# A change to a kernel

A Trainium2 kernel in Tile. Each change is traced through the code before it is run; then its result is given, and at the end why.

## The inputs

From the reference program:

~~~python
D_MODEL = 2048
BATCH = 1
SEQ = 512
DEPTH = 1
N_META = 16
SB_HEADS = 8
SB_HEAD_DIM = D_MODEL // 16
SB_WIDTH = SB_HEADS * SB_HEAD_DIM
POOL_WINDOWS = (2, 4, 8, 16)
POOL_GROUPS = len(POOL_WINDOWS)
POOL_WIDTH = D_MODEL // 2
POOL_GROUP_DIM = POOL_WIDTH // POOL_GROUPS
Q_BLOCK = 128
RMS_EPS = 1e-6
IN_SIZES = (SB_WIDTH, SB_WIDTH, SB_WIDTH, SB_WIDTH, POOL_WIDTH, POOL_WIDTH, D_MODEL, D_MODEL)
IN_COLS = sum(IN_SIZES)
DEPTH_2 = 2
MIX_WIDTH = D_MODEL
EPS = 1e-6
BLOCK = 128
NEG = -1e30
SWA_WIDTH = MIX_WIDTH // 2
SWA_HEAD_DIM = 64
SWA_Q_HEADS = SWA_WIDTH // SWA_HEAD_DIM
SWA_KV_HEADS = 2
SWA_GROUP = SWA_Q_HEADS // SWA_KV_HEADS
WINDOW = 128
MLA_WIDTH = MIX_WIDTH - SWA_WIDTH
MLA_V_DIM = 128
MLA_HEADS = MLA_WIDTH // MLA_V_DIM
MLA_NOPE_DIM = 128
MLA_ROPE_DIM = 64
MLA_QK_DIM = MLA_NOPE_DIM + MLA_ROPE_DIM
Q_LORA_RANK = 384
KV_LORA_RANK = 256
ROPE_THETA = 10000.0
A_Q = SWA_Q_HEADS * SWA_HEAD_DIM
A_KV = SWA_KV_HEADS * SWA_HEAD_DIM
A_GATE = SWA_WIDTH
def setup_inputs(seed=0):
    out = dict(first_inputs(seed))
    for name, value in second_inputs(seed + 1).items():
        if name != "x":
            out[name + "_2"] = value
    return out
def setup_inputs(seed=0):
    import zlib
    import numpy as np
    out = dict(_drawn_inputs(seed))
    spreads = {}
    factors = {'meta_tokens': 2.995,
     'norm_gain': 5.166,
     'attn_norm_g_2': 7.321,
     'swa_sinks_2': 29.784,
     'q_a_norm_g_2': 8.0,
     'kv_a_norm_g_2': 8.0,
     'final_norm_g_2': 8.096}
    for name, (base, spread) in spreads.items():
        noise = np.random.default_rng([zlib.crc32(name.encode()), seed]).standard_normal(out[name].shape)
        drawn = base * np.exp(spread * noise) if base else spread * noise
        out[name] = __import__('jax').numpy.asarray(drawn.astype(out[name].dtype))
    for name, factor in factors.items():
        out[name] = (out[name] * factor).astype(out[name].dtype)
    return out
~~~

## The kernel

This version passes the check below. Parts that the changes do not touch are left out, as marked.

~~~python
import numpy as np
import concourse.bass as bass
import concourse.tile as tile
from concourse import mybir
F32 = mybir.dt.float32
F32R = mybir.dt.float32r
AF = mybir.ActivationFunctionType
ALU = mybir.AluOpType
AX = mybir.AxisListType
PSUM = bass.MemoryType.PSUM
DRAM = bass.MemoryType.DRAM
P = 128
D = 2048
KT = D // P
S = 512
META = 16
NT = S + META
EPS = 1e-6
UW = NT
CH = 1024
STAGE_BUFS = 3
H_BUFS = 3
L_BUFS = 3
AHEAD = 2
U_BUFS = 74
SIDE_BANKS = 5
STEP = 2500
C_ID, C_TRI, C_MASK, C_D, C_COS, C_SIN, C_END = 0, 128, 256, 384, 1152, 1664, 2176
V_NG, V_FG, V_G0, V_G1, V_FG2, V_PS, V_QA, V_KV, V_SK, V_END = 0, 16, 32, 48, 64, 80, 88, 94, 98, 130
ZC0 = [0, 112, 240, 368, 496]
ZW = [512, 400, 272, 144, 16]
ZN = [128, 128, 128, 128, 16]
def mmcost(n):
    return max(108.0, 216.0 * n / 512)
class Unit:
    def __init__(self, chunks, body):
        self.chunks = chunks
        self.body = body
class K:
    def __init__(self, nc, tc, ins, out):
        self.nc, self.tc, self.i, self.out = nc, tc, ins, out
        self.clock = 0.0
        self.gens = []
        self.side_live = 0
        self.hold = None
        self.held = []
    def U(self, name, dt=F32):
        return self.up.tile([P, UW], dt, tag="u", name=name)
    def UR(self, name):
        return self.U(name, F32R)
    def small(self, name):
        return self.smp.tile([P, 4], F32, tag="sm", name=name)
    def bank(self, name):
        return self.pp.tile([P, 512], F32, tag="b", name=name)
    def side_bank(self, name):
        self.side_live += 1
        return self.bank(name)
    def done(self, n=1):
        self.side_live -= n
    def start(self, gen, ready=0.0):
        g = [gen, self.clock + ready, 0, False]
        self.gens.append(g)
        return g
    def advance(self, g):
        try:
            cost, delay, need = next(g[0])
            self.clock += cost
            g[1] = self.clock + delay
            g[2] = need
        except StopIteration:
            g[3] = True
            self.gens.remove(g)
    def poll(self):
        for g in list(self.gens):
            if g[1] <= self.clock and self.side_live + g[2] <= SIDE_BANKS:
                self.advance(g)
        if self.held and self.hold[3]:
            self.release()
    def need(self, *gs):
        for g in gs:
            while not g[3]:
                if self.side_live + g[2] > SIDE_BANKS:
                    others = [x for x in self.gens if x is not g]
                    self.advance(others[0])
                else:
                    self.advance(g)
    def run(self, plan):
        self.chunks = [c for u in plan if isinstance(u, Unit) for c in u.chunks]
        self.ci = self.si = self.di = 0
        self.staged, self.split_w = {}, {}
        for u in plan:
            if isinstance(u, Unit):
                for cost in u.body():
                    self.clock += cost
                    self.poll()
            else:
                u()
    def fetch(self, n):
        while self.di < min(n, len(self.chunks), self.si + STAGE_BUFS):
            ap = self.chunks[self.di]
            half = isinstance(ap, tuple)
            ap = ap[0] if half else ap
            w = ap.shape[-1]
            t = self.wp.tile([P, CH], F32, tag="ws", bufs=STAGE_BUFS, name="ws")
            cuts = [0, 256, w] if self.di == 0 else [0, w]
            for a, b in zip(cuts, cuts[1:]):
                self.nc.sync.dma_start(t[:, a:b], ap[:, a:b])
            self.staged[self.di] = (t, w, half)
            self.di += 1
    def ahead(self, n):
        n = min(n, len(self.chunks))
        while self.si < n:
            self.fetch(self.si + 1)
            t, w, half = self.staged.pop(self.si)
            h = self.wp.tile([P, CH], F32R, tag="wh", bufs=H_BUFS, name="wh")
            if half:
                h3 = h.rearrange("p (k c) -> p k c", c=P)
                t3 = t[:, :w].rearrange("p (k c) -> p k c", c=64)
                self.nc.scalar.copy(h3[:, :, :64], t3)
                self.nc.vector.tensor_tensor(h3[:, :, 64:], t3, h3[:, :, :64].bitcast(F32), ALU.subtract)
                self.split_w[self.si] = (h, None)
                self.si += 1
                continue
            l = self.wp.tile([P, CH], F32R, tag="wl", bufs=L_BUFS, name="wl")
            cuts = [0, 256, w] if self.si == 0 else [0, w]
            for a, b in zip(cuts, cuts[1:]):
                self.nc.scalar.copy(h[:, a:b], t[:, a:b])
                self.nc.vector.tensor_tensor(l[:, a:b], t[:, a:b], h[:, a:b].bitcast(F32), ALU.subtract)
                if self.si == 0 and a == 0:
                    self.first()
            self.split_w[self.si] = (h, l)
            self.si += 1
    def chunk(self):
        self.ahead(self.ci + 1 + AHEAD)
        self.fetch(len(self.chunks))
        w = self.split_w.pop(self.ci)
        self.ci += 1
        return w
    def mm3(self, out, a, b, start, stop, skip=False):
        (ah, al), (bh, bl) = a, b
        mm = self.nc.tensor.matmul
        mm(out, ah, bh, start=start, stop=False, skip_group_check=skip)
        mm(out, ah, bl, start=False, stop=False, skip_group_check=skip)
        mm(out, al, bh, start=False, stop=stop, skip_group_check=skip)
    def low(self, l, src, h, eng=None):
        (eng or self.nc.vector).tensor_tensor(l, src, h.bitcast(F32), ALU.subtract)
    def split(self, h, l, src, eng=None):
        self.nc.scalar.copy(h, src)
        self.low(l, src, h, eng)
    def gemm(self, chunk, kts, rhs, outs, first, last, off=0, m=P, stride=None):
        st = stride or m
        wh, wl = chunk
        for n, kt in enumerate(kts):
            sl = slice(off + n * st, off + n * st + m)
            xh, xl = rhs[kt]
            a, z = first and n == 0, last and n == len(kts) - 1
            mm = self.nc.tensor.matmul
            for w, x, s, e in ((wh, xh, a, False), (wh, xl, False, False), (wl, xh, False, z)):
                for ps, lo, hi in outs:
                    mm(ps, w[:, sl], x[:, lo:hi], start=s, stop=e)
            if n % 2 == 1 or n == len(kts) - 1:
                yield (2 if n % 2 else 1) * 3 * sum(mmcost(hi - lo) for _, lo, hi in outs)
    def evacuate(self, f, b):
        if self.hold is not None and not self.hold[3]:
            self.held.append((f, b))
            if sum(len(x) if isinstance(x, list) else 1 for _, x in self.held) >= 6:
                self.release()
        else:
            f(b)
    def release(self):
        self.need(self.hold)
        self.hold = None
        for f, b in self.held:
            f(b)
        self.held.clear()
    def unit(self, src, rhs, evac, ntok=S, lo=0, kts=None, pre=None):
        nk = src.shape[-1] // P
        kts = kts or list(range(nk))
        chunks = [src[:, c:min(c + CH, nk * P)] for c in range(0, nk * P, CH)]
        def body():
            if pre:
                pre()
            if ntok <= 512:
                b = self.bank("pm")
                outs = [(b[:, :ntok], lo, lo + ntok)]
            else:
                h = ntok // 2
                b = [self.bank("pm"), self.bank("pm2")]
                outs = [(b[0][:, :h], lo, lo + h), (b[1][:, :h], lo + h, lo + ntok)]
            for c in range(len(chunks)):
                w = self.chunk()
                yield from self.gemm(w, kts[c * 8:c * 8 + 8], rhs, outs, c == 0, c == len(chunks) - 1)
            self.evacuate(evac, b)
        return Unit(chunks, body)
    def pair_unit(self, srcs, rhs, evacs, lo=0):
        chunks = [s[:, c * CH:c * CH + CH] for c in range(2) for s in srcs]
        def body():
            bs = [self.bank("pm") for _ in srcs]
            for c in range(2):
                for n, b in enumerate(bs):
                    w = self.chunk()
                    yield from self.gemm(w, list(range(c * 8, c * 8 + 8)), rhs, [(b[:, :S], lo, lo + S)], c == 0, c == 1)
                    if c == 1:
                        self.evacuate(evacs[n], b)
        return Unit(chunks, body)
    def rsqrt(self, ms, out, n, cost=0):
        nc = self.nc
        y = self.U("rsy")
        t = self.U("rst")
        nc.scalar.activation(y[:, :n], ms[:, :n], AF.Ln)
        nc.scalar.activation(y[:, :n], y[:, :n], AF.Exp, scale=-0.5)
        yield cost, 2500, 0
        nc.vector.tensor_tensor(t[:, :n], y[:, :n], y[:, :n], ALU.mult)
        nc.vector.scalar_tensor_tensor(t[:, :n], t[:, :n], -0.5, ms[:, :n], ALU.mult, ALU.mult)
        nc.vector.scalar_tensor_tensor(out[:, :n], t[:, :n], 1.5, y[:, :n], ALU.add, ALU.mult)
    def colsum(self, accs, n, name, ones=None):
        accs = accs if isinstance(accs, list) else [accs]
        pcs = [(0, n)] if n <= 512 else [(0, n // 2), (n // 2, n)]
        r = []
        for a, b in pcs:
            ps = self.side_bank(name)
            for x, acc in enumerate(accs):
                self.nc.tensor.matmul(ps[:, :b - a], self.ones if ones is None else ones, acc[:, a:b], start=x == 0, stop=x == len(accs) - 1)
            r.append((ps, a, b))
        return r
    def rms_gen(self, acc, n, nfeat, out, delay=8000, fast=False):
        ones = None
        if not fast:
            yield 0, delay, 0
            acc, ones = self.halves(acc, n), self.trir[:, P:]
            delay = 2500
        yield 0, delay, 2
        ms = self.U("ms")
        for ps, a, b in self.colsum(acc, n, "pms", ones):
            sc = 1.0 / nfeat if fast else -1.0 / nfeat
            self.nc.vector.tensor_scalar(ms[:, a:b], ps[:, :b - a], sc, EPS, ALU.mult, ALU.add)
            self.done()
        yield from self.rsqrt(ms, out, n, (4 if fast else 2) * mmcost(n))
    def halves(self, acc, n):
        h, l = self.UR("ach"), self.UR("acl")
        self.split(h[:, :n], l[:, :n], acc[:, :n])
        return [h, l]
    def addto(self, acc, src, n, first):
        if first:
            self.nc.gpsimd.tensor_copy(acc[:, :n], src[:, :n])
        else:
            self.nc.gpsimd.tensor_tensor(acc[:, :n], acc[:, :n], src[:, :n], ALU.add)
    def sigmoid_of(self, p, n=S):
        nc = self.nc
        e = self.U("sg")
        nc.vector.tensor_scalar(e[:, :n], p, -80.0, None, ALU.max)
        nc.scalar.activation(e[:, :n], e[:, :n], AF.Exp, scale=-1.0)
        nc.scalar.activation(e[:, :n], e[:, :n], AF.Ln, bias=1.0)
        nc.scalar.activation(e[:, :n], e[:, :n], AF.Exp, scale=-1.0)
        return e
    def build(self):
        nc, tc, i = self.nc, self.tc, self.i
        with tc.tile_pool(name="cst", bufs=1) as cp, tc.tile_pool(name="wp", bufs=1, reuse_waits="tile") as self.wp, \
                tc.tile_pool(name="up", bufs=U_BUFS, reuse_waits="tile") as self.up, \
                tc.tile_pool(name="smp", bufs=16, reuse_waits="tile") as self.smp, \
                tc.tile_pool(name="pp", bufs=8, space=PSUM, reuse_waits="tile") as self.pp, \
                tc.tile_pool(name="dp", bufs=1, space=DRAM) as self.dp, tc.manual_schedule():
            nc.scalar.preload_act_table_set("natural_log_exp_and_others")
            self.vec = cp.tile([P, V_END], F32, name="vec")
            self.cst = cp.tile([P, C_END], F32, name="cst")
# ... lines 266 to 269 left out
            self.ones = cp.tile([P, P], F32, name="ones")
            nc.vector.memset(self.ones, 1.0)
            self.trir = cp.tile([P, 2 * P], F32R, name="trir")
            self.rsb = cp.tile([P, NT], F32, name="rsb")
            self.rsq = cp.tile([P, S], F32, name="rsq")
            self.rs1 = cp.tile([P, S], F32, name="rs1")
            self.v4 = [cp.tile([16, 2, P], F32R, name=f"v4_{n}") for n in range(2)]
            self.xs = [self.dp.tile([KT, P, S], F32, name=f"xs{n}") for n in range(2)]
# ... lines 278 to 281 left out
            self.run(plan)
    def vcol(self, base, n):
        return self.vec[:, base + n:base + n + 1]
    def block1(self, plan):
# ... lines 286 to 288 left out
        def load():
            acc = [self.U("acc0"), self.U("acc1")]
            xts = []
            for kt in range(KT):
                if kt in (1, 8, 12):
                    self.fetch((1, 8, 12).index(kt) + 1)
# ... lines 295 to 299 left out
            def scale_x():
                kt = len(self.X)
                xt = xts[kt]
                h, l = self.UR("xh"), self.UR("xl")
                g = self.vcol(V_NG, kt)
                nc.scalar.activation(h, xt, AF.Copy, scale=g)
                nc.vector.scalar_tensor_tensor(l, xt, g, h.bitcast(F32), ALU.mult, ALU.subtract)
                self.X.append((h, l))
            self.first = scale_x
            for n in range(3):
                self.ahead(n + 1)
                while len(self.X) < (8, 12, KT)[n]:
                    scale_x()
            def sums():
                nc.sync.dma_start(self.cst, i["cst"])
                for kt in range(KT):
                    sq = self.U("sq")
                    nc.scalar.activation(sq, xts[kt], AF.Square)
                    a, e = acc[kt % 2], (nc.gpsimd, nc.vector)[kt % 2]
                    if kt < 2:
                        e.tensor_copy(a, sq)
                    else:
                        e.tensor_tensor(a, a, sq, ALU.add)
                    if kt % 2:
                        yield 0, 1000, 0
                nc.scalar.copy(self.trir[:, :P], self.cst[:, C_TRI:C_TRI + P])
                nc.vector.tensor_scalar(self.trir[:, P:], self.ones, -1.0, None, ALU.mult)
                yield from self.rms_gen(acc, NT, D, self.rsb, 5000, True)
                nc.vector.tensor_scalar(self.rsq, self.rsb[:, META:], P ** -0.5, None, ALU.mult)
            self.hold = self.start(sums(), 15000)
        X = self.X
        hd = [dict() for _ in range(8)]
        self.oa = []
        def wt(n):
            return i["w_in"][n]
        def ev_gate(d, key):
            def f(b):
                p, gs = self.U("p"), self.U("gs")
                nc.vector.tensor_tensor(p[:, :S], b, self.rsb[:, META:], ALU.mult)
                e = self.sigmoid_of(p[:, :S])
                nc.gpsimd.tensor_tensor(gs[:, :S], p[:, :S], e[:, :S], ALU.mult)
                d[key] = gs
            return f
        def ev_q(d):
            def f(b):
                q, h, l = self.U("q"), self.UR("qh"), self.UR("ql")
                nc.vector.tensor_tensor(q[:, :S], b, self.rsq, ALU.mult)
                self.split(h[:, :S], l[:, :S], q[:, :S])
                d["q"] = (h, l)
            return f
        def full(b, name):
            t = self.U(name)
            h = NT // 2
            for n in range(2):
                nc.vector.tensor_tensor(t[:, n * h:n * h + h], b[n][:, :h], self.rsb[:, n * h:n * h + h], ALU.mult)
            return t
        def ev_k(d):
            def f(b):
                t, h, l = full(b, "k"), self.UR("kh"), self.UR("kl")
                self.split(h, l, t, nc.gpsimd)
                d["k"] = (h, l)
                self.start(self.stick(d))
            return f
        def ev_v(d):
            def f(b):
                d["v"] = full(b, "v")
            return f
        plan.append(load)
        for h in range(8):
            d = hd[h]
            d["n"] = h
            if h:
                plan.append(self.unit(wt(24 + h), X, ev_gate(d, "gs"), lo=META))
                plan.append(self.unit(wt(h), X, ev_q(d), lo=META))
            else:
                plan.append(self.pair_unit([wt(24), wt(0)], X, [ev_gate(d, "gs"), ev_q(d)], lo=META))
            plan.append(self.unit(wt(16 + h), X, ev_v(d), ntok=NT))
            plan.append(self.unit(wt(8 + h), X, ev_k(d), ntok=NT))
        merged = [None] * KT
        sm = {}
        def ev_m(n):
            def f(b):
                p = self.U("p")
                nc.vector.tensor_tensor(p[:, :S], b, self.rsb[:, META:], ALU.mult)
                sm[n] = self.sigmoid_of(p[:, :S])
            return f
        def ev_ya(n):
            def f(b):
                merged[n] = self.U("mg")
                nc.vector.tensor_tensor(merged[n][:, :S], b, sm.pop(n)[:, :S], ALU.mult)
            return f
        LAG = 4
        drain = lambda: self.need(*list(self.gens))
        for n in range(KT + LAG):
            if n < KT:
                plan.append(self.unit(wt(48 + n), X, ev_m(n), lo=META))
            if n == LAG - 1:
                plan.append(drain)
            if n >= LAG - 1 and n - LAG + 1 < KT:
                plan.append(self.unit(i["w_au"][n - LAG + 1], self.oa, ev_ya(n - LAG + 1)))
        self.op = []
        us, gps, ug = {}, {}, {}
        def ev_u(t):
            def f(b):
                u = full(b, "uf")
                g = t // 2
                w = 2 << g
                cur, k = u, 1
                while k < w:
                    nx = self.U("win")
                    lo = META - w + 2 * k
                    nc.gpsimd.tensor_tensor(nx[:, lo:], cur[:, lo:], cur[:, lo - k:NT - k], ALU.add)
                    cur, k = nx, 2 * k
                def rest():
                    yield 0, 1300 * (g + 1) + 500, 0
                    pl = self.U("pl")
                    nc.vector.scalar_tensor_tensor(pl[:, :S], cur[:, META:], 1.0 / w, u[:, META:], ALU.mult, ALU.subtract)
                    h, l = self.UR("plh"), self.UR("pll")
                    self.split(h[:, :S], l[:, :S], pl[:, :S])
                    us[t] = (h, l)
                ug[t] = self.start(rest())
            return f
        def mix(g):
            chunks = [i["w_pl"][g]]
            def body():
                w = self.chunk()
                self.need(ug.pop(2 * g), ug.pop(2 * g + 1))
                rhs = [us.pop(2 * g), us.pop(2 * g + 1)]
                for e in range(2):
                    b = self.bank("pm")
                    yield from self.gemm(w, [0, 1], rhs, [(b, 0, S)], True, True, off=e * P, stride=2 * P)
                    t = 2 * g + e
                    o, h, l = self.U("opf"), self.UR("oph"), self.UR("opl")
                    nc.vector.scalar_tensor_tensor(o[:, :S], b, self.vcol(V_PS, t), gps.pop(t)[:, :S], ALU.mult, ALU.mult)
                    self.split(h[:, :S], l[:, :S], o[:, :S])
                    self.op.append((h, l))
# ... lines 436 to 444 left out
        plan.append(self.unit(wt(64), X, ev_m(0), lo=META))
        plan.append(mix(3))
        ms = []
        def fold(n):
            t = merged[n]
            h, l = self.UR("mh"), self.UR("ml")
            self.split(h[:, :S], l[:, :S], t[:, :S], nc.gpsimd if n % 2 else None)
            ms.append((h, l))
            merged[n] = None
        def ev_yp(n):
            def f(b):
                t = self.U("yp")
                nc.vector.tensor_tensor(t[:, :S], b, sm.pop(n)[:, :S], ALU.mult)
                nc.gpsimd.tensor_tensor(merged[n][:, :S], merged[n][:, :S], t[:, :S], ALU.add)
                if n >= KT - 2:
                    self.need(st["fold"])
                    fold(n)
            return f
# ... lines 463 to 466 left out
        def start_fold():
            X.clear()
            def folds():
                for n in range(KT - 2):
                    fold(n)
                    yield 0, 600, 0
            st["fold"] = self.start(folds())
# ... lines 474 to 476 left out
        acc = {}
        def ev_out(n):
            def f(b):
                if n == 0:
                    self.op.clear()
                    acc[0], acc[1] = self.U("acc1"), self.U("acc2")
                xr, hs, fg = xres.pop(n), self.U("hs"), self.U("fgx")
                nc.vector.tensor_tensor(hs[:, :S], b, xr[:, :S], ALU.add)
                nc.scalar.activation(fg[:, :S], hs[:, :S], AF.Copy, scale=self.vcol(V_FG, n))
                nc.sync.dma_start(self.xs[0][n], fg[:, :S])
                h, l = self.UR("xh"), self.UR("xl")
                g = self.vcol(V_G0, n)
                nc.scalar.activation(h[:, :S], fg[:, :S], AF.Copy, scale=g)
                nc.vector.scalar_tensor_tensor(l[:, :S], fg[:, :S], g, h[:, :S].bitcast(F32), ALU.mult, ALU.subtract)
                for a, t in ((0, hs), (1, fg)):
                    sq = self.U("sq")
                    nc.scalar.activation(sq[:, :S], t[:, :S], AF.Square)
                    self.addto(acc[a], sq, S, n == 0)
                self.X.append((h, l))
            return f
        xres = {}
        def pre_x(n):
            def f():
                xres[n] = self.U("xr")
                nc.sync.dma_start(xres[n][:, :S], i["xT"][n][:, META:])
            return f
        for n in range(KT):
            plan.append(self.unit(i["w_out"][n], ms, ev_out(n), pre=pre_x(n)))
        def rms2():
            ms.clear()
            self.norm = self.hold = self.start(self.rms_both(acc))
        plan.append(rms2)
    def rms_both(self, acc):
        nc = self.nc
        yield 0, 6000, 0
# ... lines 512 to 528 left out
    def stick(self, d):
# ... lines 530 to 547 left out
        rest = [self.UR("sph"), self.UR("spl")], [self.UR("ah"), self.UR("al")], [self.UR("ch"), self.UR("cl")]
        off = {2: 0, 3: 272, 4: 416}
        def place(which, b):
            if b >= 2:
                return [t[:ZN[b], off[b]:off[b] + ZW[b]] for t in rest[which]]
            return [t[:, :ZW[b]] for t in (self.UR("sh"), self.UR("sl"))]
        def mask(t, b):
            dw = min(112 if b == 0 else P, ZW[b])
            base = META if b == 0 else 0
            nc.gpsimd.affine_select(t[:ZN[b], :dw], t[:ZN[b], :dw], [[1, dw]], ALU.is_gt, 0.0, base=base, channel_multiplier=-1)
        def scores(b):
            nb, w, c0 = ZN[b], ZW[b], ZC0[b]
            z[b] = self.side_bank("z")
            o = z[b][:nb, :w]
            ks, qs = slice(b * P, b * P + nb), slice(c0, S)
            self.mm3(o, (k[0][:, ks], k[1][:, ks]), (q[0][:, qs], q[1][:, qs]), True, True, True)
            a = spa[b] = self.U("spa")[:nb, :w]
            nc.scalar.activation(a, o, AF.Abs)
            nc.scalar.activation(a, a, AF.Exp, scale=-1.0)
            nc.scalar.activation(a, a, AF.Ln, bias=1.0)
            return 3 * mmcost(w)
        def soft(b):
            nb, w = ZN[b], ZW[b]
            s = spf[b] = spa.pop(b)
            nc.vector.scalar_tensor_tensor(s, z[b][:nb, :w], 0.0, s, ALU.max, ALU.add)
            mask(s, b)
            return 0
        def halves(b):
            s = spf[b]
            sp[b] = place(0, b)
            self.split(sp[b][0], sp[b][1], s, nc.gpsimd if b < 2 else None)
            if b == 4:
                cum[4] = sp[4]
            elif b:
                n2 = ZN[b + 1]
                nc.gpsimd.tensor_tensor(s[:n2, P:], s[:n2, P:], spf.pop(b + 1), ALU.add)
            return 0
        def later(b):
            cum[b] = place(2, b)
            self.split(cum[b][0], cum[b][1], spf[b])
            return 0
        def weights(b):
# ... lines 590 to 595 left out
            for t, b2, lhs in parts:
                lo = ZC0[b2] - ZC0[b]
                for x in range(2):
                    mm(o[:nb, lo:lo + ZW[b2]], lhs, t[x], start=False, stop=b2 == b and x == 1, skip_group_check=True)
                    c += mmcost(ZW[b2])
            a = af[b] = self.U("af")[:nb, :w]
# ... lines 602 to 607 left out
        def probs(b):
            am[b] = place(1, b)
            self.split(am[b][0], am[b][1], af.pop(b))
            return 0
        W, Z = weights, scores
        for ops, need in (
            (((Z, 4), (Z, 3)), 1),
            (((soft, 4), (soft, 3), (Z, 2)), 1),
# ... lines 616 to 624 left out
        ):
            c = 0
            for f, b in ops:
                c += f(b)
            yield c, STEP, need
        k = q = None
        yield 0, 1500, 1
        spf.clear()
        rest[0].clear()
        rest[2].clear()
        o = self.side_bank("o")
        c = 0
        for n, (x, y) in enumerate(((0, 0), (0, 1), (1, 0))):
            for b in range(5):
                vv = v4[:, x] if b == 4 else (vh, vl)[x][:, b * P:b * P + P]
                mm(o[:, ZC0[b]:S], vv, am[b][y], start=n == 0 and b == 0, stop=n == 2 and b == 4, skip_group_check=True)
                c += mmcost(ZW[b])
        t, h, l = self.U("of"), self.UR("oh"), self.UR("ol")
        nc.vector.tensor_tensor(t[:, :S], o, d.pop("gs")[:, :S], ALU.mult)
        self.done()
        yield c, 1500, 0
        self.split(h[:, :S], l[:, :S], t[:, :S])
        self.oa.append((h, l))
    def layer(self, plan, l):
        nc, i = self.nc, self.i
        X = self.X
        w2 = i["w_in_2"][l]
        st = {}
        def rs_ready():
            if self.norm is not None:
                self.need(self.norm)
                self.norm = None
                nc.vector.tensor_scalar(self.rsq, self.rsb[:, :S], 64 ** -0.5, None, ALU.mult)
        def scaled(b, name, rs=None):
            rs_ready()
            t = self.U(name)
            nc.vector.tensor_tensor(t[:, :S], b, (self.rsb if rs is None else rs)[:, :S], ALU.mult)
            return t
        def ev_ka(b):
            t = scaled(b, "kf")
            st["K"] = []
            for kv in range(2):
                hh, ll = self.UR("khh"), self.UR("kll")
                src = t[64 * kv:64 * kv + 64, :S]
                own, oth = slice(64 * kv, 64 * kv + 64), slice(64 - 64 * kv, 128 - 64 * kv)
                nc.scalar.copy(hh[own, :S], src)
                nc.scalar.copy(hh[oth, :S], src)
                self.low(ll[own, :S], src, hh[own, :S])
                self.low(ll[oth, :S], src, hh[own, :S])
                st["K"].append((hh, ll))
        def ev_va(b):
            st["gv"] = self.start(va_gen(scaled(b, "vf")))
# ... lines 677 to 692 left out
        def stack(t):
            sa, sb = self.UR("sa"), self.UR("sb")
            nc.scalar.copy(sa[:64, :S], t[:64, :S])
            nc.scalar.copy(sb[64:, :S], t[64:, :S])
            self.low(sa[64:, :S], t[:64, :S], sa[:64, :S])
            self.low(sb[:64, :S], t[64:, :S], sb[64:, :S])
            return sa, sb
        qs = {}
        self.ya = ya = []
        def ev_qa(n):
            def f(b):
                qs[n] = stack(scaled(b, "qf", self.rsq))
            return f
        def gate(b):
            p, gs = scaled(b, "p"), self.U("gs")
            e = self.sigmoid_of(p[:, :S])
            nc.gpsimd.tensor_tensor(gs[:, :S], p[:, :S], e[:, :S], ALU.mult)
            return gs
        def ev_ga(n):
            def f(b):
                self.need(st["gv"])
                self.swa_last = self.start(self.swa(l, n, qs.pop(n), gate(b), st["K"][n // 4], st["V"][n // 4], ya), 3000)
            return f
        plan.append(self.pair_unit([w2[8], w2[9]], X, [ev_ka, ev_va]))
        for n in range(8):
            plan.append(self.unit(w2[n], X, ev_qa(n)))
            plan.append(self.unit(w2[10 + n], X, ev_ga(n)))
        cf = {"q": [], "k": []}
        cn = {"q": [], "k": []}
        accs = {}
        def ev_c(key, n, last):
            def f(b):
                t = scaled(b, "cf")
                if n == 0:
                    accs[key] = self.U("cacc")
                sq = self.U("sq")
                nc.scalar.activation(sq[:, :S], t[:, :S], AF.Square)
                self.addto(accs[key], sq, S, n == 0)
                cf[key].append(t)
                if last:
                    st["g" + key] = self.start(norm_c(key))
            return f
        def norm_c(key):
            rc = self.U("rc")
            nf = len(cf[key])
            yield from self.rms_gen(accs.pop(key), S, nf * P, rc, 4000)
            if key == "q":
                nc.vector.tensor_scalar(rc[:, :S], rc[:, :S], 192 ** -0.5, None, ALU.mult)
            base = V_QA + 3 * l if key == "q" else V_KV + 2 * l
            for n in range(nf):
                t = cf[key][n]
                h, lo = self.UR("cnh"), self.UR("cnl")
                nc.vector.scalar_tensor_tensor(t[:, :S], t[:, :S], self.vcol(base, n), rc[:, :S], ALU.mult, ALU.mult)
                self.split(h[:, :S], lo[:, :S], t[:, :S])
                cn[key].append((h, lo))
            cf[key].clear()
            yield 0, 0, 0
        def rope(x, n, use):
            t1, t2 = self.U("rp1"), self.U("rp2")
            yield 0, 800, 0
            nc.gpsimd.tensor_tensor(t1[:n, :S], x[:n, :S], self.cos[:n], ALU.mult)
            for a in range(0, n, 32):
                o = a + 32 if a % 64 == 0 else a - 32
                nc.vector.tensor_tensor(t2[o:o + 32, :S], x[a:a + 32, :S], self.sin[a:a + 32], ALU.mult)
            yield 0, 2500, 0
            nc.gpsimd.tensor_tensor(t1[:n, :S], t1[:n, :S], t2[:n, :S], ALU.add)
            yield 0, 1500, 0
            use(t1)
        def kr_unit():
            src = i["w_kr"][l]
            chunks = [(src[:, :512],), (src[:, 512:],)]
            def body():
                b = self.bank("pm")
                for c in range(2):
                    w = self.chunk()[0]
                    for n in range(8):
                        for p in range(2):
                            mm = nc.tensor.matmul
                            mm(b, w[:, n * P:n * P + P], X[8 * c + n][p][:, :S], start=c + n + p == 0, stop=c + n + p == 9)
                        yield 2 * mmcost(S)
                rs_ready()
                x, t = self.U("krf"), self.U("krt")
                nc.scalar.copy(t[:64, :S], b[64:])
                nc.vector.tensor_tensor(x[:64, :S], b[:64], t[:64, :S], ALU.add)
                nc.vector.tensor_tensor(x[:64, :S], x[:64, :S], self.rsb[:64, :S], ALU.mult)
                def use(r):
                    h, lo = self.UR("krh"), self.UR("krl")
                    nc.scalar.copy(h[:64, :S], r[:64, :S])
                    nc.scalar.copy(h[64:, :S], r[:64, :S])
                    self.low(lo[:64, :S], r[:64, :S], h[:64, :S])
                    self.low(lo[64:, :S], r[:64, :S], h[:64, :S])
                    st["KR"] = (h, lo)
                st["gr"] = self.start(rope(x, 64, use))
            return Unit(chunks, body)
        for n in range(3):
            plan.append(self.unit(w2[18 + n], X, ev_c("q", n, n == 2)))
        for n in range(2):
            plan.append(self.unit(w2[21 + n], X, ev_c("k", n, n == 1)))
        plan.append(kr_unit())
        gb = {}
        def ev_gb(n):
            def f(b):
                gb[n] = gate(b)
            return f
        for n in range(8):
            plan.append(self.unit(w2[23 + n], X, ev_gb(n)))
        self.yb = yb = {}
        pr = {}
        def head(h):
            hh, ll = self.UR("mh"), self.UR("ml")
            def f(b):
                nc.scalar.copy(hh[:, :S], b)
                self.low(ll[:, :S], b, hh[:, :S])
            return (hh, ll), f
        def proj(n):
            w = i["w_mla"][l, n]
            chunks = [w[:, 0:768], w[:, 768:1536], w[:, 1536:2176]]
            def body():
                if n == 0:
                    self.need(st["gq"], st["gk"], st["gr"])
                cq, ck = cn["q"], cn["k"]
                d = {}
                pr[n] = d
                c = self.chunk()
                b = self.bank("pm")
                yield from self.gemm(c, [0, 1, 2], cq, [(b, 0, S)], True, True)
                x = self.U("qrf")
                nc.scalar.copy(x[:, :S], b)
                def use(r):
                    d["qr"] = stack(r)
                d["gr"] = self.start(rope(x, P, use))
                b = self.bank("pm")
                d["qn0"], f = head(0)
                yield from self.gemm(c, [0, 1, 2], cq, [(b, 0, S)], True, True, off=384)
                f(b)
                c = self.chunk()
                b = self.bank("pm")
                d["kn0"], f = head(0)
                yield from self.gemm(c, [0, 1], ck, [(b, 0, S)], True, True, off=512)
                f(b)
                vs = []
                for half in range(2):
                    b = self.bank("pm")
                    for t in range(2):
                        ts = slice((2 * half + t) * P, (2 * half + t) * P + P)
                        for kt in range(2):
                            ws = slice(kt * 256, kt * 256 + 256)
                            self.mm3(b[:, t * 256:t * 256 + 256], (ck[kt][0][:, ts], ck[kt][1][:, ts]),
                                     (c[0][:, ws], c[1][:, ws]), kt == 0, kt == 1)
                        yield 6 * 109
                    pv, f = head(0)
                    f(b)
                    vs.append(pv)
                d["v"] = vs
                self.start(self.mla(l, 2 * n, d, st["KR"], gb.pop(2 * n), yb), 8000)
                c = self.chunk()
                b = self.bank("pm")
                d["qn1"], f = head(1)
                yield from self.gemm(c, [0, 1, 2], cq, [(b, 0, S)], True, True)
                f(b)
                b = self.bank("pm")
                d["kn1"], f = head(1)
                yield from self.gemm(c, [0, 1], ck, [(b, 0, S)], True, True, off=384)
                f(b)
                self.start(self.mla(l, 2 * n + 1, d, st["KR"], gb.pop(2 * n + 1), yb), 8000)
                if n == 3:
                    cn["q"].clear()
                    cn["k"].clear()
            return Unit(chunks, body)
        part = {}
        def ev_wa(n):
            def f(b):
                xr = xres.pop(n)
                part[n] = self.U("part")
                nc.vector.tensor_tensor(part[n][:, :S], b, xr[:, :S], ALU.add)
            return f
        xres = {}
        def pre_x(n):
            def f():
                for j in ([0, 1] if n == 0 else [n + 1] if n + 1 < KT else []):
                    xr = xres[j] = self.U("xr")
                    nc.sync.dma_start(xr[:, :S], self.xs[l][j])
                    if l == 0:
                        nc.gpsimd.tensor_tensor(xr[:, :S], xr[:, :S], self.rs1, ALU.mult)
            return f
        def clear_x():
            self.need(self.swa_last)
            X.clear()
            st.pop("K")
            st.pop("V")
        plan.append(clear_x)
        wo = i["w_out_2"][l]
        at = {0: [0], 3: [1], 7: [2], 10: [3]}
        for n in range(KT):
            for p in at.get(n, []):
                plan.append(proj(p))
            plan.append(self.unit(wo[n][:, :CH], ya, ev_wa(n), pre=pre_x(n)))
        ybl = []
        def drain():
            ya.clear()
            self.need(*list(self.gens))
            ybl.extend(yb[n] for n in range(8))
            yb.clear()
        plan.append(drain)
        acc = {}
        def ev_wb(n):
            def f(b):
                if n == 0:
                    acc[0] = self.U("xacc")
                x = self.U("x1")
                nc.vector.tensor_tensor(x[:, :S], b, part.pop(n)[:, :S], ALU.add)
                sq = self.U("sq")
                nc.scalar.activation(sq[:, :S], x[:, :S], AF.Square)
                self.addto(acc[0], sq, S, n == 0)
                nc.sync.dma_start(self.xs[1][n], x[:, :S])
                h, lo = self.UR("xh"), self.UR("xl")
                g = self.vcol(V_G1, n)
                nc.scalar.activation(h[:, :S], x[:, :S], AF.Copy, scale=g)
                nc.vector.scalar_tensor_tensor(lo[:, :S], x[:, :S], g, h[:, :S].bitcast(F32), ALU.mult, ALU.subtract)
                X.append((h, lo))
            return f
        if l == 0:
            for n in range(KT):
                plan.append(self.unit(wo[n][:, CH:], ybl, ev_wb(n)))
            def end():
                ybl.clear()
                self.norm = self.hold = self.start(self.rms_gen(acc.pop(0), S, D, self.rsb))
            plan.append(end)
            return
        H = S // 2
        xg = {}
        def ev_last(n, t):
            def f(b):
                if n == 0:
                    acc[t] = [self.U("xacc")]
                x, sq = self.U("x2"), self.U("sq")
                if n % 2 == 0:
                    xg[n // 2, t] = self.U("xg")
                nc.vector.tensor_tensor(x[:, :H], b[:, :H], part[n][:, t * H:t * H + H], ALU.add)
                def rest():
                    yield 0, 1200, 0
                    nc.scalar.activation(sq[:, :H], x[:, :H], AF.Square)
                    if n < KT - 1:
                        self.addto(acc[t][0], sq, H, n == 0)
                    else:
                        acc[t].append(sq)
                    nc.scalar.activation(xg[n // 2, t][:, n % 2 * H:n % 2 * H + H], x[:, :H], AF.Copy, scale=self.vcol(V_FG2, n))
                g = self.start(rest())
                if n == KT - 1:
                    self.need(g)
                    g = self.start(finish(t))
                    if t:
                        self.need(g)
            return f
        def store(t, n, x):
            dst = self.out[2 * n:2 * n + 2].rearrange("a p c -> p a c")[:, :, t * H:t * H + H]
            (nc.sync, nc.scalar)[n % 2].dma_start(dst, x[:, :S].rearrange("p (a c) -> p a c", a=2))
        def finish(t):
            rs = self.U("rsl")
            late = []
            yield from self.rms_gen(acc.pop(t), H, D, rs, 5000, True)
            for n in range(KT // 2):
                x = xg.pop((n, t))
                x3 = x[:, :S].rearrange("p (a c) -> p a c", a=2)
                eng = nc.gpsimd if n % 3 == 1 else nc.vector
                eng.tensor_tensor(x3, x3, rs[:, :H].unsqueeze(1).to_broadcast([P, 2, H]), ALU.mult)
                late.append((n, x))
                if len(late) > 1 or t:
                    store(t, *late.pop(0))
                yield 0, 2600, 0
            for x in late:
                store(t, *x)
        for t in range(2):
            for n in range(KT):
                plan.append(self.unit(wo[n][:, CH:], ybl, ev_last(n, t), ntok=H, lo=t * H))
    def swa(self, l, n, S2, gs, kk, vv, ya):
        nc = self.nc
        mm = nc.tensor.matmul
        ps, pr = {}, {}
        D0 = self.cst[:, C_D:C_D + 512]
        D1 = self.cst[:, C_D + 256:C_D + 768]
        for a in range(2):
            yield 0, 0, 2
            hd = 2 * n + a
            slope = 2.0 ** (-8.0 * (hd + 1) / 16)
            s = [self.side_bank("s0"), self.side_bank("s1")]
            for qb in range(4):
                k0 = max(0, P * (qb - 1))
                o = s[qb // 2][:, (qb % 2) * 256:(qb % 2) * 256 + 256]
                q = S2[a][:, qb * P:qb * P + P]
                mm(o, q, kk[0][:, k0:k0 + 256], start=True, stop=False)
                mm(o, q, kk[1][:, k0:k0 + 256], start=False, stop=True)
            pb = [self.U("p0"), self.U("p1")]
            m, sm, es = self.small("m"), self.small("sm"), self.small("es")
            sink = self.vcol(V_SK, 16 * l + hd)
            for c in range(2):
                nc.vector.scalar_tensor_tensor(pb[c][:, :S], (D0, D1)[c], -slope, s[c], ALU.mult, ALU.add)
                nc.vector.tensor_reduce(m[:, 2 * c:2 * c + 2], pb[c][:, :S].rearrange("p (a b) -> p a b", a=2), AX.X, ALU.max)
            nc.vector.tensor_scalar(m, m, sink, -1.0, ALU.max, ALU.mult)
            self.done(2)
            yield 8 * 109, 3000, 0
            for qb in range(4):
                t = pb[qb // 2][:, (qb % 2) * 256:(qb % 2) * 256 + 256]
                nc.scalar.activation(t, t, AF.Exp, bias=m[:, qb:qb + 1], accum_out=sm[:, qb:qb + 1])
            nc.scalar.activation(es, m, AF.Exp, bias=sink)
            yield 0, 2000, 0
            nc.vector.tensor_tensor(sm, sm, es, ALU.add)
            nc.vector.reciprocal(sm, sm)
            for qb in range(4):
                t = pb[qb // 2][:, (qb % 2) * 256:(qb % 2) * 256 + 256]
                nc.gpsimd.tensor_scalar(t, t, sm[:, qb:qb + 1], 1.0, ALU.mult, ALU.mult)
            pr[a] = pb
        S2 = None
        yield 0, 3000, 2
        pt = {}
        for a in range(2):
            t = [self.side_bank("t0"), self.side_bank("t1")]
            pb = pr.pop(a)
            def tr(kb, qb):
                half = 0 if qb == kb + 1 or kb == 0 and qb == 0 else 1
                c = (kb % 2) * 256 + (qb - kb) * P
                s = (qb % 2) * 256 + half * P
                nc.tensor.transpose(t[kb // 2][:, c:c + P], pb[qb // 2][:, s:s + P], self.ident)
            pt[a] = []
# ... lines 1017 to 1028 left out
        y, h, lo = self.U("yf"), self.UR("yh"), self.UR("yl")
        t = self.U("yt")
        os = [self.side_bank("o0"), self.side_bank("o1")]
        for a in range(2):
            o = os[a]
            for x, (kb, q) in enumerate((kb, q) for kb in range(4) for q in range(2)):
                w = 256 if kb < 3 else P
                c = (kb % 2) * 256
                mm(o[:, kb * P:kb * P + w], vv[:, kb * P:kb * P + P], pt[a][kb // 2][q][:, c:c + w],
                   start=x == 0, stop=x == 7, skip_group_check=True)
            r, r2 = slice(64 * a, 64 * a + 64), slice(64 - 64 * a, 128 - 64 * a)
            nc.scalar.copy(t[r, :S], o[r2])
            nc.vector.tensor_tensor(y[r, :S], o[r], t[r, :S], ALU.add)
        nc.gpsimd.tensor_tensor(y[:, :S], y[:, :S], gs[:, :S], ALU.mult)
        self.done(2)
        yield 16 * 109, 4000, 0
        self.split(h[:, :S], lo[:, :S], y[:, :S], nc.gpsimd)
        ya.append((h, lo))
    def mla(self, l, hd, d, kr, gs, yb):
# ... lines 1048 to 1051 left out
        yield 0, 0, 3
        self.need(d["gr"])
        qn, kn, qr = d[f"qn{a}"], d[f"kn{a}"], d["qr"][a]
        s = [self.side_bank("s") for _ in range(3)]
# ... lines 1056 to 1067 left out
        for qb in (3, 2, 0, 1):
# ... lines 1069 to 1071 left out
            dg = o[:, w - P:]
            nc.vector.tensor_tensor(dg, dg, self.maskneg, ALU.add)
            nc.vector.tensor_reduce(ms[:, qb:qb + 1], o, AX.X, ALU.max, negate=True)
        yield c, 3000, 0
        for qb in (3, 2, 0, 1):
# ... lines 1077 to 1088 left out
        for qb in (3, 2, 0, 1):
            bk, c0 = place[qb]
            t = pb[bk][:, c0:c0 + (qb + 1) * P]
            nc.gpsimd.tensor_scalar(t, t, sm[:, qb:qb + 1], 1.0, ALU.mult, ALU.mult)
        yield 0, 5000, 3
        where = {0: (0, 0), 1: (1, 0), 3: (1, 384), 2: (2, 0)}
# ... lines 1095 to 1112 left out
        for x in range(3):
            v, p = ((0, 0), (0, 1), (1, 0))[x]
            for kb in range(4):
# ... lines 1116 to 1119 left out
                mm(o[:, kb * P:], vt[:, vc:vc + P], pt[n][p][:, c0:c0 + w],
                   start=x == 0 and kb == 0, stop=x == 2 and kb == 3, skip_group_check=True)
                c += mmcost(w)
        y, h, lo = self.U("yf"), self.UR("yh"), self.UR("yl")
        nc.vector.tensor_tensor(y[:, :S], o, gs[:, :S], ALU.mult)
        self.done()
        yield c, 1500, 0
        self.split(h[:, :S], lo[:, :S], y[:, :S], nc.gpsimd)
        yb[hd] = (h, lo)
def layouts(v):
    c = np.ascontiguousarray
    f = np.float32
    def coltiles(w, n):
        k = w.shape[0] // P
        return c(w[:, :n * P].reshape(k, P, n, P).transpose(2, 1, 0, 3).reshape(n, P, k * P))
    def cols(g):
        return g.reshape(-1, P).T
    a = {}
    hs = np.concatenate([v["meta_tokens"], v["x"][0]], axis=0)
    a["xT"] = c(hs.T.reshape(KT, P, NT))
    a["w_in"] = coltiles(v["w_in"][0], 80)
    a["w_au"] = coltiles(v["w_attn_up"][0], 16)
# ... lines 1142 to 1146 left out
    a["w_in_2"] = np.stack([coltiles(full[l], 31) for l in range(2)])
    a["w_kr"] = c(w2[:, :, 2944:3008].reshape(2, KT, P, 64).transpose(0, 2, 1, 3).reshape(2, P, KT * 64))
    a["w_out_2"] = np.stack([coltiles(v["w_out_2"][l], 16) for l in range(2)])
    qb = v["w_q_b_2"].reshape(2, 3, P, 8, 192)
# ... lines 1151 to 1180 left out
    k[:, C_COS:C_COS + S] = np.tile(cs, (4, 1))
# ... lines 1182 to 1184 left out
def kernel(**inputs):
    import concourse.bacc as bacc
    from concourse.bass_utils import run_bass_kernel_spmd
    arrays = layouts({n: np.asarray(t) for n, t in inputs.items()})
    nc = bacc.Bacc("TRN2", target_bir_lowering=False, num_devices=1)
    ins = {n: nc.dram_tensor(n, t.shape, mybir.dt.from_np(t.dtype), kind="ExternalInput").ap() for n, t in arrays.items()}
    out = nc.dram_tensor("out", (KT, P, S), F32, kind="ExternalOutput").ap()
    with tile.TileContext(nc) as tc:
        K(nc, tc, ins, out).build()
    res = run_bass_kernel_spmd(nc, [arrays], core_ids=[0])
    o = res.results[0]["out"].reshape(D, S)
    return np.ascontiguousarray(o.T).reshape(1, S, D)
~~~

## The check

Each version is built for the chip and then run in the instruction-level simulator with its race detector on. The run must end, and the outputs must be finite and agree with the reference within bounds. A version can fail by a data race, a semaphore race, a deadlock, NaN or inf, wrong values, a read of memory that it has not written, or a refusal by the build. The simulator fills memory that was never written with NaN and refuses most reads of bytes that still belong to an earlier tile. Tile gives a tile its slot at its first write; tiles of one tag take their slots in the order in which the code first writes them, while other ready work may be reordered; a deadlock over slots is found when the kernel is built.

## Change 1, to the kernel above

~~~diff
--- before.py
+++ after.py
@@ -19,10 +19,10 @@
 UW = NT
 CH = 1024
 STAGE_BUFS = 3
-H_BUFS = 3
-L_BUFS = 3
-AHEAD = 2
-U_BUFS = 74
+H_BUFS = 4
+L_BUFS = 4
+AHEAD = 3
+U_BUFS = 70
 SIDE_BANKS = 5
 STEP = 2500
 C_ID, C_TRI, C_MASK, C_D, C_COS, C_SIN, C_END = 0, 128, 256, 384, 1152, 1664, 2176
@@ -95,6 +95,7 @@
                     self.poll()
             else:
                 u()
+        self.need(*list(self.gens))
     def fetch(self, n):
         while self.di < min(n, len(self.chunks), self.si + STAGE_BUFS):
             ap = self.chunks[self.di]
@@ -920,51 +921,66 @@
             plan.append(end)
             return
         H = S // 2
-        xg = {}
-        def ev_last(n, t):
+        NL = H_BUFS
+        xg, kept, rests = {}, {}, []
+        def ev_last(n, lo, hi):
             def f(b):
                 if n == 0:
-                    acc[t] = [self.U("xacc")]
+                    acc[0] = self.U("xacc")
+                w = hi - lo
                 x, sq = self.U("x2"), self.U("sq")
-                if n % 2 == 0:
-                    xg[n // 2, t] = self.U("xg")
-                nc.vector.tensor_tensor(x[:, :H], b[:, :H], part[n][:, t * H:t * H + H], ALU.add)
+                nc.vector.tensor_tensor(x[:, :w], b[:, :w], part[n][:, lo:hi], ALU.add)
                 def rest():
                     yield 0, 1200, 0
-                    nc.scalar.activation(sq[:, :H], x[:, :H], AF.Square)
-                    if n < KT - 1:
-                        self.addto(acc[t][0], sq, H, n == 0)
-                    else:
-                        acc[t].append(sq)
-                    nc.scalar.activation(xg[n // 2, t][:, n % 2 * H:n % 2 * H + H], x[:, :H], AF.Copy, scale=self.vcol(V_FG2, n))
-                g = self.start(rest())
+                    nc.scalar.activation(sq[:, :w], x[:, :w], AF.Square)
+                    if n == 0:
+                        nc.gpsimd.tensor_copy(acc[0][:, lo:hi], sq[:, :w])
+                    elif n < KT - 1:
+                        nc.gpsimd.tensor_tensor(acc[0][:, lo:hi], acc[0][:, lo:hi], sq[:, :w], ALU.add)
+                    for t in range(lo // H, hi // H):
+                        key = n // 2, t
+                        if key not in xg:
+                            xg[key] = self.U("xg")
+                        c = t * H - lo
+                        nc.scalar.activation(xg[key][:, n % 2 * H:n % 2 * H + H], x[:, c:c + H], AF.Copy, scale=self.vcol(V_FG2, n))
+                rests.append(self.start(rest()))
                 if n == KT - 1:
-                    self.need(g)
-                    g = self.start(finish(t))
-                    if t:
+                    self.need(*rests)
+                    g = self.start(finish(lo // H, [acc[0][:, lo:hi], sq]))
+                    if hi == S:
                         self.need(g)
             return f
         def store(t, n, x):
             dst = self.out[2 * n:2 * n + 2].rearrange("a p c -> p a c")[:, :, t * H:t * H + H]
             (nc.sync, nc.scalar)[n % 2].dma_start(dst, x[:, :S].rearrange("p (a c) -> p a c", a=2))
-        def finish(t):
+        def finish(t, accs):
             rs = self.U("rsl")
             late = []
-            yield from self.rms_gen(acc.pop(t), H, D, rs, 5000, True)
+            yield from self.rms_gen(accs, H, D, rs, 0 if t else 2000, True)
             for n in range(KT // 2):
                 x = xg.pop((n, t))
                 x3 = x[:, :S].rearrange("p (a c) -> p a c", a=2)
-                eng = nc.gpsimd if n % 3 == 1 else nc.vector
+                eng = nc.gpsimd if t and n % 3 == 1 else nc.vector
                 eng.tensor_tensor(x3, x3, rs[:, :H].unsqueeze(1).to_broadcast([P, 2, H]), ALU.mult)
                 late.append((n, x))
                 if len(late) > 1 or t:
                     store(t, *late.pop(0))
-                yield 0, 2600, 0
+                yield 0, 600, 0
             for x in late:
                 store(t, *x)
+        def half(n, t):
+            def body():
+                if not t:
+                    kept[n] = self.chunk()
+                b = self.bank("pm")
+                yield from self.gemm(kept[n], range(8), ybl, [(b[:, :H], t * H, t * H + H)], True, True)
+                ev_last(n, t * H, t * H + H)(b)
+            return Unit([] if t else [wo[n][:, CH:]], body)
+        for n in range(KT - NL):
+            plan.append(self.unit(wo[n][:, CH:], ybl, ev_last(n, 0, S)))
         for t in range(2):
-            for n in range(KT):
-                plan.append(self.unit(wo[n][:, CH:], ybl, ev_last(n, t), ntok=H, lo=t * H))
+            for n in range(KT - NL, KT):
+                plan.append(half(n, t))
     def swa(self, l, n, S2, gs, kk, vv, ya):
         nc = self.nc
         mm = nc.tensor.matmul
~~~

### Trace

1. Inventory.
- Constants: `H_BUFS`/`L_BUFS` 3 to 4, `AHEAD` 2 to 3 (tags `wh`, `wl`), and `U_BUFS` 74 to 70 (tag `u`).
- `run`: a final `self.need(*list(self.gens))`.
- `ev_last`: signature `(n, lo, hi)`, one shared `acc[0]` instead of one per half, `xg` made inside `rest`, and a list `rests`.
- `finish`: takes a list of accumulators, shorter delays, vector only for t = 0.
- `half`: keeps weight chunks in `kept`, and t = 1 units carry no chunks.
- Plan: n = 0..11 at 512 columns, n = 12..15 in two halves.

2. SBUF space. The visible total is within 5 KiB of the limit, so it is added in bytes. The `u` pool is 70 × 2112 = 147840. `wp` is 3 × 4096 + 4 × 4096 + 4 × 4096 = 45056. Constants: vec 520, cst 8704, ones 512, trir 1024, rsb 2112, rsq 2048, rs1 2048, v4 2 × 1024 = 2048, together 19016. `smp` is 16 × 16 = 256 before padding. The sum is 212168 against about 208 KiB. The old version had 74 × 2112 + 36864 + 19016 + 256 = 212424, so the new one needs 256 bytes less. It fits wherever the old one did.

3. Weight ring with four slots. `chunk()` runs `self.ahead(self.ci + 1 + AHEAD)`. First trip, ci = 0: splits up to index 3 exist, the first three from `load`; four `wh` slots hold 0..3. At ci = 1, index 4 takes the slot of chunk 0, whose gemm was emitted before the next `chunk()`. In `proj`, each `c` is fully used before `c = self.chunk()` is called again. `kr_unit` chunks write only `wh`, so `wl` is never the tighter tag. `fetch` still limits staging to `self.si + STAGE_BUFS`, which is 3. Nothing waits on a later reader.

4. Kept chunks: can a kept slot be overwritten, or is a fifth one needed? The last four chunks of the whole plan are n = 12..15, because t = 1 units return `Unit([] ...)`. At the `chunk()` of n = 12, `ahead` reaches n = 15, which takes the slot of n = 11. The gemm of n = 11 has already been emitted. At n = 13..15, `n = min(n, len(self.chunks))` stops further allocation. `NL = H_BUFS` = 4 exactly matches. For t = 1, `kept[n]` exists because every t = 0 unit ran earlier in the plan. This place holds by the `min`.

5. PSUM and operands in the tail. The full unit uses `ntok=S`, one bank of 512 fp32, which is 2 KiB. `half` writes `b[:, :H]` in a fresh bank per call, starting at k = 0 and stopping on the last `wl` product with `last=True`. `range(8)` supports `len` and `enumerate`. `ybl` has 8 pairs, filled in `drain` before the first unit. Each group has its own bank, so no group clears another's written bits, which the Trainium skill's PSUM page says a first matmul does over the whole bank.

6. `ev_last` by hand.
- n = 0: `acc[0]` is created, `x[:, :512]` = bank + `part[0][:, 0:512]`. In `rest`, the square goes to `sq[:, :512]` and gpsimd copies all 512 columns into `acc[0]`. Keys (0,0) and (0,1) are made; c is 0, then 256.
- n = 1: 512 columns are added, and the second halves of both `xg` tiles are written.
- n = 11: keys (5,0), (5,1), second half.
- n = 12, t = 0: lo = 0, hi = 256, `range(0, 1)`, new key (6,0), c = 0.
- n = 12, t = 1: `range(1, 2)`, key (6,1), c = 256 − 256 = 0.
- n = 15: `sq` is not added but handed to `finish`.

All 8 keys per t are filled in both halves. The gpsimd operands are SBUF only.

7. Does a `rest` run before the copy at n = 0, or too late for `finish`? `poll` walks `self.gens` in start order with equal delays, so n = 0 comes first. At n = 15, `self.need(*rests)` completes every outstanding `rest`, finished ones being skipped by `while not g[3]`. The accumulator is complete in program order except for the handed `sq`.

8. `finish(0, ...)` reads `acc[0][:, 0:256]` while t = 1 adds into columns 256:512. These are disjoint bytes, and any overlap would be ordered by the dependency tracking. `colsum` gets a two-element list with n = 256: one piece, two matmuls with start at x = 0 and stop at x = 1, one `side_bank`, one `done()`. `sq[:, 0:256]` was written by the square at w = 256. `fast=True` gives the scale 1/D with `self.ones`. The sum covers n = 0..14 plus 15, as before.

9. Is `finish(0)` ever left unfinished? Only `finish(1)` is needed explicitly (`hi == S`). The first may still have stores to emit after the last unit; the new line in `run` drains every generator. All output tiles are stored: with t = 0, `late` holds one and is flushed after the loop. The shorter delays touch only the emission clock; the multiply, store and readers are ordered by tile dependencies.

10. 70 `u` slots: does any point in emission order need more? Releases depend on a tile's accessors, so live means not yet last read. Last `gate` units: X 32 + ya 16 + cn 10 + KR 2 + gb 6 + p, sg, gs = 69 at n = 6; at n = 7 X has had its last read. `ev_out` at n = 14: ms 32 + X 28 + acc 2 + hs, fg, h, l, sq = 67, with xr 68 at most. `mix(3)`: X 32 + merged 16 + op 12 + us 4 + gps 2 + sm 1 = 67; `o` makes 68, then gps is released and h, l give 69. w_au: 48 + 12 merged + 3 sm + p + sg = 65. These fit, but narrowly.

11. Less certain places for slots: `stick` overlapped with the next head, two `swa` generators late in the gates, and `proj(3)` while `mla(5)` may still run. The last has about part 10, ya 16, cn 10, KR 2, xr 2, yb 10 and gs 3, plus `mla` temporaries and d. Bodies of `stick`, `mla`, `va_gen` and the plan near `ev_u` are partly left out, so these sums cannot be closed. The tail itself needs part 16 + ybl 16 + xg 16 + acc and temporaries, far below 70.

12. Weighing. The rewritten tail closes in shapes, sums, keys and drain. The riskiest new access is the t = 1 reading of `kept[n]`, closed by `n = min(n, len(self.chunks))` with `NL = H_BUFS`. The only remaining danger is a build-time slot deadlock at 70; printed peaks reach 69. The forecast is a pass, with D as the alternative.

Verdict before the run: it passes the check (chance of passing: 75 in 100).

### Result

The version passed the check.

## Why change 1 passed

A near version produced NaN or inf:

~~~text
output 0 (1, 512, 2048): relative error nan (under 2e-2 is asked for); farthest at (0, 0, 1792): nan for -4.311671733856201; 65536 of 1048576 elements are not finite
~~~

From that version to this one:

~~~diff
--- before.py
+++ after.py
@@ -96,4 +96,5 @@
             else:
                 u()
+        self.need(*list(self.gens))
     def fetch(self, n):
         while self.di < min(n, len(self.chunks), self.si + STAGE_BUFS):
@@ -922,5 +923,5 @@
         H = S // 2
         NL = H_BUFS
-        xg, kept = {}, {}
+        xg, kept, rests = {}, {}, []
         def ev_last(n, lo, hi):
             def f(b):
@@ -943,7 +944,7 @@
                         c = t * H - lo
                         nc.scalar.activation(xg[key][:, n % 2 * H:n % 2 * H + H], x[:, c:c + H], AF.Copy, scale=self.vcol(V_FG2, n))
-                g = self.start(rest())
+                rests.append(self.start(rest()))
                 if n == KT - 1:
-                    self.need(g)
+                    self.need(*rests)
                     g = self.start(finish(lo // H, [acc[0][:, lo:hi], sq]))
                     if hi == S:
@@ -960,5 +961,5 @@
                 x = xg.pop((n, t))
                 x3 = x[:, :S].rearrange("p (a c) -> p a c", a=2)
-                eng = nc.gpsimd if n % 3 == 1 else nc.vector
+                eng = nc.gpsimd if t and n % 3 == 1 else nc.vector
                 eng.tensor_tensor(x3, x3, rs[:, :H].unsqueeze(1).to_broadcast([P, 2, H]), ALU.mult)
                 late.append((n, x))
~~~

The easiest place to break was the end of `finish(0, ...)`. For t = 0, `late` always keeps one tile back, so `store` of pair 7 sits after the loop's last `yield 0, 600, 0` and needs one more resume. `if hi == S:` forces only `finish(1, ...)`, and `need` advances the generator it is given. The new last line of `run`, `self.need(*list(self.gens))`, supplies the resume.

The near version lacked it. Counted by hand from the printed costs, four t = 1 units give 4 × 4 polls of 2 × 3 × 108 = 648. The 2000 delay resumes at poll 5, which adds 432; the 2500 delay ends at poll 9; pairs 0 to 7 are then multiplied at polls 9 to 16. No poll remains for the flush.

The message fits: 65536 = 256 features × 256 tokens, from feature 1792 = 14 × 128 and token 0, which is pair 7 of t = 0. The task's rule that the simulator fills memory that was never written with NaN supplies the value. `need(*rests)` is likely only a safeguard here: one half unit is 2592, above the 1200 wait. The old code had 16 t = 1 units after the first `finish`, so its flush was reached by polling.

On a chip. No chip run of this version is shown, and a pass in the simulator leaves that open.

The trace in hindsight. Step 9 decided it: it asks whether `finish(0)` is left unfinished and closes it with the drain in `run`. Step 12 ranks `kept[n]` as riskiest, whereas the near run failed at the flush step 9 had covered. One number is false, in step 11: "xr 2". Before `proj(3)`, which precedes unit n = 10, `pre_x(9)` has loaded only tile 10 and `ev_wa(9)` has popped 9, so it is 1. Steps 10 and 11 rest partly on left-out lines (`gps`, `stick`, `mla`). The pass settles their open doubt: 70 `u` slots build without a deadlock. It also settles that the SBUF total of step 2 fits.

To carry over. When work runs in polled generators and a change shortens what follows one, count the remaining polls against its yields, and check that some line drains it to its last store.
